# Forgetting attention, mLSTM and memory attention block with output layer norm

A Trainium2 kernel in Tile, and a series of changes to it. Each change is traced through the code, then its result is given.

The kernel handles 2048 tokens in four blocks of 512, two blocks per call of `half`. Each half projects the input with float32r matmuls on high and low parts, then runs memory attention over 256 entries, an mLSTM in chunks of 128 tokens, and six heads of causal attention with forget gates. Attention is split in two: `att_max` finds row maxima for an item, and `att_sum` for the item in `pend` follows one item later with the exponentials and the product with the values. The high parts of keys and queries sit in fixed buffers `KMB` and `QMB` handed out in rotation, other data sits in tagged tiles with a set number of slots, and intermediate results pass through DRAM scratch. The framework derives every wait from the reads and writes in code order; a last loop multiplies by `wo`, adds the scaled input and applies the layer norm.

## The kernel

This version passes the check below.

~~~python
import math
from contextlib import ExitStack
import numpy as np
import concourse.bass as bass
import concourse.tile as tile
from concourse import mybir
from concourse.masks import make_identity
from concourse._compat import with_exitstack
F32 = mybir.dt.float32
F32R = mybir.dt.float32r
BF16 = mybir.dt.bfloat16
AF = mybir.ActivationFunctionType
ALU = mybir.AluOpType
AX = mybir.AxisListType
PSUM = bass.MemoryType.PSUM
DRAM = bass.MemoryType.DRAM
P = 128
D = 1024
T = 2048
KT = D // P
BLK = 512
NBLK = T // BLK
FH, FD = 6, 64
LH, LD = 4, 96
LW = LH * LD
MH = 4
NMEM = 256
EPS = 1e-5
ALPHA = 2.0 ** 0.25
NEG = -1e30
KAPPA_INV = 4.0 * math.sqrt(LD)
O_FQ, O_FK, O_FV, O_FF, O_FZ = 0, 384, 768, 1152, 1158
O_MQ, O_MK, O_MV, O_MI, O_MF, O_MO, O_MZ = 1542, 1926, 2310, 2694, 2698, 2702, 3086
O_RQ, O_RZ = 3470, 3726
def _cols():
    r = lambda a, n: list(range(a, a + n))
    groups = [r(O_FF, 6) + r(O_MF, 4) + r(O_MI, 4) + r(O_RZ, 256)]
    groups += [r(O_RQ, 128), r(O_RQ + 128, 128)]
    groups += [r(O_MQ + 128 * j, 128) for j in range(3)]
    groups += [r(O_MK + 128 * j, 128) for j in range(3)]
    rows = r(O_MV, LW) + r(O_MO, LW) + r(O_MZ, LW)
    groups += [rows[288 * j:288 * (j + 1)] for j in range(4)]
    for p in range(FH // 2):
        for h in (2 * p, 2 * p + 1):
            groups.append(r(O_FQ + 64 * h, 64) + r(O_FK + 64 * h, 64))
        groups.append(r(O_FV + 128 * p, 128) + r(O_FZ + 128 * p, 128))
    return groups
GROUPS = _cols()
G_GATE, G_RQ, G_LQK, G_LROW, G_FOX = 0, 1, 3, 9, 13
MGROUPS = [list(range(0, 128)), list(range(128, 256)), list(range(256, 512))]
def _offsets(groups):
    off, o = [], 0
    for g in groups:
        off.append(o)
        o += KT * len(g)
    return off, o
W_OFF, W_TOT = _offsets(GROUPS)
M_OFF, M_TOT = _offsets(MGROUPS)
@with_exitstack
def kernel_body(ctx: ExitStack, tc: tile.TileContext, xt, x, wg, memt, wm, wo, cw, gb, ng, lg, lb, out):
    nc = tc.nc
    PE, ACT, DVE, POOL, SP = nc.tensor, nc.scalar, nc.vector, nc.gpsimd, nc.sync
    def pool(name, bufs, space=None):
        kw = {"space": space} if space is not None else {}
        return ctx.enter_context(tc.tile_pool(name=name, bufs=bufs, **kw))
    cp = pool("const", 1)
    sp = pool("sb", 2)
    pp = pool("ps", 1, PSUM)
    dp = pool("dram", 1, DRAM)
    BUFS = dict(x=16, raw=3, w=5, kb=5, qb=3, v=8, p=2, ph=2, pl=3, acc=2, ot=1, zs=4, tz=2, y=2,
                ta=6, cst=2, st=2, mx=2, pj=2, o=1, ms=1, sm=3, gs=6)
    n = [0]
    def sb(shape, dt, tag, name=None):
        n[0] += 1
        return sp.tile(shape, dt, tag=tag, name=f"{name or tag}_{n[0]}", bufs=BUFS[tag])
    def ps(tag):
        n[0] += 1
        return pp.tile([P, 512], F32, tag=tag, name=f"{tag}_{n[0]}", bufs=BUFS[tag])
    def const(shape, dt, name):
        return cp.tile(shape, dt, tag=name, name=name)
    def dram(shape, dt, name):
        return dp.tile(shape, dt, tag=name, name=name)
    mm = PE.matmul
    def dma(out, in_):
        fix = lambda a: a.bitcast(F32) if a.dtype == F32R else a
        SP.dma_start(out=fix(out), in_=fix(in_))
    ident = const([P, P], F32, "ident")
    make_identity(nc, ident)
    ident_r = const([P, P], F32R, "ident_r")
    DVE.tensor_copy(ident_r, ident)
    ident_b = const([P, P], BF16, "ident_b")
    DVE.tensor_copy(ident_b, ident)
    stack2 = const([P, 64], F32, "stack2")
    DVE.tensor_tensor(stack2, ident[:, 0:64], ident[:, 64:128], op=ALU.add)
    twos = const([P, 1], F32, "twos")
    POOL.memset(twos, 2.0)
    mrow_b = const([P, P], BF16, "mrow_b")
    POOL.memset(mrow_b, 0.0)
    POOL.affine_select(mrow_b, mrow_b, pattern=[[-1, P]], compare_op=ALU.is_ge, fill=NEG, base=0,
                       channel_multiplier=1)
    mcol_b = const([P, 2, P], BF16, "mcol_b")
    POOL.memset(mcol_b[:, 0, :], NEG)
    POOL.memset(mcol_b[:, 1, :], 0.0)
    POOL.affine_select(mcol_b[:, 1, :], mcol_b[:, 1, :], pattern=[[1, P]], compare_op=ALU.is_ge, fill=NEG,
                       base=0, channel_multiplier=-1)
    ones_c = const([FH, 1], F32, "ones_c")
    POOL.memset(ones_c, 1.0)
    mhalf = const([P, LH], F32, "mhalf")
    POOL.memset(mhalf, -0.5)
    gb_sb = const([P, 14], F32, "gb_sb")
    dma(out=gb_sb, in_=gb.partition_broadcast(P))
    ng_sb = const([P, LW], F32, "ng_sb")
    cw_sb = const([P, 6, 5], F32, "cw_sb")
    zero_r = const([2, NMEM], F32R, "zero_r")
    POOL.memset(zero_r.bitcast(F32), 0.0)
    tail = const([P, 6, 3], F32, "tail")
    POOL.memset(tail, 0.0)
    cc = const([FH, 1], F32, "ccarry")
    POOL.memset(cc, 0.0)
    mcar = const([LH, 1], F32, "mcarry")
    POOL.memset(mcar, 0.0)
    NKM, NQM = 5, 3
    KMB = [const([P, BLK], F32R, f"km{i}") for i in range(NKM)]
    QMB = [const([P, BLK], F32R, f"qm{i}") for i in range(NQM)]
    for t_ in KMB + QMB:
        POOL.memset(t_.bitcast(F32)[64:68, :], 1.0)
    rot = {"k": 0, "q": 0}
    def km_next():
        rot["k"] += 1
        return KMB[(rot["k"] - 1) % NKM]
    def qm_next():
        rot["q"] += 1
        return QMB[(rot["q"] - 1) % NQM]
    qk_scr = [dram([2 * LW, BLK], F32, f"qk_scr{b}") for b in range(NBLK)]
    row_scr = [dram([P, LH * 97 + 2 * LW], F32, f"row_scr{t}") for t in range(T // P)]
    c_scr = [dram([FH, 2, BLK], F32, f"c_scr{b}") for b in range(NBLK)]
    m_scr = [dram([LH, BLK], F32, f"m_scr{b}") for b in range(NBLK)]
    d_scr = [dram([LH, 4], F32, f"d_scr{b}") for b in range(NBLK)]
    y_scr = [dram([BLK, D], F32, f"y_scr{b}") for b in range(NBLK)]
    km_scr = {}
    kb_scr = {}
    v_scr = {}
    def split(raw, dst_hi, dst_lo):
        ACT.copy(dst_hi, raw)
        DVE.tensor_tensor(dst_lo, raw, dst_hi.bitcast(F32), op=ALU.subtract)
    def load_w(src, off, ncol):
        hi, lo = [], []
        nk = 8 if ncol == 128 else 4
        for k0 in range(0, KT, nk):
            raw = sb([P, 1152], F32, "raw")
            dma(out=raw[:, 0:nk * ncol], in_=src[:, off + k0 * ncol:off + (k0 + nk) * ncol])
            h = sb([P, 1152], F32R, "w", "wh")
            l = sb([P, 1152], F32R, "w", "wl")
            split(raw[:, 0:nk * ncol], h[:, 0:nk * ncol], l[:, 0:nk * ncol])
            hi.append(h)
            lo.append(l)
        def acc(part, k):
            t_ = (hi if part == 0 else lo)[k // nk]
            return t_[:, (k % nk) * ncol:(k % nk + 1) * ncol]
        return acc
    xs = {}
    def load_x(b):
        hi, lo = [], []
        for k0 in range(0, KT, 2):
            raw = sb([P, 1152], F32, "raw")
            dma(out=raw[:, 0:1024], in_=xt[b, :, k0 * BLK:(k0 + 2) * BLK])
            h = sb([P, 1024], F32R, "x", "xh")
            l = sb([P, 1024], F32R, "x", "xl")
            split(raw[:, 0:1024], h, l)
            hi.append(h)
            lo.append(l)
        xs[b] = lambda part, k: (hi if part == 0 else lo)[k // 2][:, (k % 2) * BLK:(k % 2 + 1) * BLK]
    PASSES = ((0, 0), (0, 1), (1, 0))
    def proj_cols(w, xa, nfree=BLK):
        t_ = ps("pj")
        for k in range(KT):
            for i, (a, b) in enumerate(PASSES):
                mm(t_[:, 0:nfree], w(a, k), xa(b, k), start=(k == 0 and i == 0), stop=(k == KT - 1 and i == 2))
        return t_
    def proj_rows(w, xa, c0, dst):
        for k in range(KT):
            for i, (a, b) in enumerate(PASSES):
                mm(dst, xa(a, k)[:, c0:c0 + P], w(b, k), start=(k == 0 and i == 0), stop=(k == KT - 1 and i == 2))
    def make_q(src):
        qm, qb = qm_next(), sb([P, BLK], F32R, "qb")
        ACT.activation(qm[0:64, :], src, AF.Copy, scale=0.125)
        DVE.scalar_tensor_tensor(qb[64:128, :], src, 0.125, qm[0:64, :].bitcast(F32), op0=ALU.mult,
                                 op1=ALU.subtract)
        dma(out=qb[0:64, :], in_=qm[0:64, :])
        return qm, qb
    def make_k(src, nk, lo_part):
        km, kb = km_next(), sb([P, BLK], F32R, "kb")
        ACT.copy(kb[64:128, 0:nk], src)
        if lo_part:
            ACT.copy(km[0:64, 0:nk], src)
            DVE.tensor_tensor(kb[0:64, 0:nk], src, km[0:64, 0:nk].bitcast(F32), op=ALU.subtract)
        else:
            DVE.tensor_tensor(kb[0:64, 0:nk], src, kb[64:128, 0:nk].bitcast(F32), op=ALU.subtract)
            dma(out=km[0:64, 0:nk], in_=kb[64:128, 0:nk])
        return km, kb
    def att_max(it):
        qm, ks, diag = it["qm"], it["ks"], it["diag"]
        npc = len(ks)
        m4 = sb([P, 4], F32, "sm", "m4")
        if not diag:
            km = ks[0][0]
            for s2 in range(2):
                t_ = ps("mx")
                for s in range(2):
                    mm(t_[:, s * 256:(s + 1) * 256], qm[0:64, (2 * s2 + s) * P:(2 * s2 + s + 1) * P],
                       km[0:64, 0:NMEM], start=True, stop=True)
                DVE.tensor_reduce(m4[:, 2 * s2:2 * s2 + 2], t_.rearrange("p (s k) -> p s k", s=2), axis=AX.X,
                                  op=ALU.max)
        else:
            mp = sb([P, 4, NBLK], F32, "sm", "mp")
            for s in range(4):
                for i, (km, kb, nk) in enumerate(ks):
                    dg = i == npc - 1
                    t_ = ps("mx")
                    ncol = (s + 1) * P if dg else BLK
                    w_ = max(256, ncol)
                    mm(t_[:, 0:w_], qm[0:66, s * P:(s + 1) * P], km[0:66, 0:w_], start=True, stop=not dg)
                    if dg:
                        mm(t_[:, s * P:(s + 1) * P], ident_b, mrow_b, start=False, stop=True)
                    DVE.reduce_max(mp[:, s, i:i + 1], t_[:, 0:ncol], axis=AX.X)
            if npc > 1:
                DVE.reduce_max(m4, mp[:, :, 0:npc], axis=AX.X)
            else:
                m4 = mp[:, :, 0]
        r8 = sb([P, 2, 4], F32R, "sm", "r8")
        DVE.tensor_scalar(r8[:, 0, :], m4, -1.0, None, op0=ALU.mult)
        DVE.scalar_tensor_tensor(r8[:, 1, :], m4, -1.0, r8[:, 0, :].bitcast(F32), op0=ALU.mult, op1=ALU.subtract)
        t_ = ps("ms")
        PE.transpose(t_.bitcast(F32R)[0:8, 0:P], r8.rearrange("p a b -> p (a b)"), ident_r)
        rr = sb([8, P], F32R, "sm", "rr")
        DVE.tensor_copy(rr, t_[0:8, 0:P])
        for i in range(2):
            dma(out=qm[66 + i:67 + i, :], in_=rr[4 * i:4 * i + 4, :])
    def att_sum(it):
        qm, qb, ks, diag, vget = it["qm"], it["qb"], it["ks"], it["diag"], it["v"]
        o = ps("o")
        chunks = []
        for i in reversed(range(len(ks))):
            km, kb, nk = ks[i]
            dg = diag and i == len(ks) - 1
            for j in range(nk // P):
                chunks.append((km, kb, j, i, min(j * P, 256) if dg else 0, dg))
        hold = diag and len(ks) == 1
        acc = None
        for ci, (km, kb, j, i, q0, dg) in enumerate(chunks):
            nq = BLK - q0
            last = ci == len(chunks) - 1
            st = ps("st")
            kc = slice(j * P, (j + 1) * P)
            mm(st[:, 0:nq], km[0:68, kc], qm[0:68, q0:BLK], start=True, stop=False)
            if dg and j < 3:
                mm(st[:, 0:P], ident_b, mcol_b[:, 1, :], start=False, stop=False)
            elif dg:
                mm(st[:, 0:256], ident_b, mcol_b.rearrange("p a b -> p (a b)"), start=False, stop=False)
            mm(st[:, 0:nq], kb[:, kc], qb[:, q0:BLK], start=False, stop=True)
            p_ = sb([P, BLK], F32, "acc" if ci == 0 else "p")
            ph = sb([P, BLK], F32R, "ph")
            pl = sb([P, BLK], F32R, "pl")
            ACT.activation(p_[:, 0:nq], st[:, 0:nq], AF.Exp)
            ACT.copy(ph[:, 0:nq], p_[:, 0:nq])
            DVE.tensor_tensor(pl[:, 0:nq], p_[:, 0:nq], ph[:, 0:nq].bitcast(F32), op=ALU.subtract)
            v_ = vget(i, j)
            mm(o[:, q0:BLK], v_, ph[:, 0:nq], start=(ci == 0), stop=False)
            if hold and ci == 0:
                held = (v_, pl)
            else:
                mm(o[:, q0:BLK], v_, pl[:, 0:nq], start=False, stop=last and not hold)
            if ci == 0:
                acc = p_
            else:
                POOL.tensor_tensor(acc[:, q0:BLK], acc[:, q0:BLK], p_[:, 0:nq], op=ALU.add)
        if hold:
            mm(o, held[0], held[1], start=False, stop=True)
        ot = sb([P, BLK], F32, "ot")
        ACT.copy(ot, o)
        t_ = ps("ms")
        for s in range(4):
            mm(t_[:, s * 64:(s + 1) * 64], ot[:, s * P:(s + 1) * P], stack2, start=True, stop=True)
        for s in range(4):
            mm(t_[:, 256 + s:257 + s], acc[:, s * P:(s + 1) * P], twos, start=True, stop=True)
        rec = sb([P, 4], F32, "sm", "rec")
        DVE.reciprocal(rec, t_[:, 256:260])
        yt = it["y"]
        DVE.tensor_tensor(yt, t_[:, 0:256].rearrange("p (s d) -> p s d", s=4),
                          rec.unsqueeze(2).broadcast_to([P, 4, 64]), op=ALU.mult)
        DVE.tensor_tensor(yt, yt, it["zs"], op=ALU.mult)
    def put_y(b, col, ytile, w_):
        dma(out=y_scr[b][:, col:col + w_].rearrange("(s p) c -> p s c", p=P), in_=ytile)
    def gates(hf, g14):
        f10 = g14[:, :, 0:10]
        def small(name):
            return sb([P, 8, 10], F32, "gs", name)
        nx, ax, e, z2, h_ = (small(s) for s in ("nx", "ax", "e", "z2", "hh"))
        z = ax
        DVE.tensor_scalar(nx, f10, 0.0, None, op0=ALU.min)
        DVE.scalar_tensor_tensor(ax, f10, -1.0, f10, op0=ALU.mult, op1=ALU.max)
        ACT.activation(e, ax, AF.Exp, scale=-1.0)
        DVE.tensor_scalar(z, e, 2.0, None, op0=ALU.add)
        DVE.reciprocal(z2, z)
        DVE.tensor_tensor(z, e, z2, op=ALU.mult)
        DVE.tensor_tensor(z2, z, z, op=ALU.mult)
        DVE.tensor_scalar(h_, z2, 1.0 / 17.0, None, op0=ALU.mult)
        for d_ in (15, 13, 11, 9, 7, 5, 3):
            DVE.scalar_tensor_tensor(h_, h_, 1.0 / d_, z2, op0=ALU.add, op1=ALU.mult)
        DVE.scalar_tensor_tensor(h_, h_, 1.0, z, op0=ALU.add, op1=ALU.mult)
        res = []
        lsps = []
        for bi in range(2):
            lsp = sb([P, 4, 68], F32, "tz", "lsp")
            bs = slice(4 * bi, 4 * bi + 4)
            POOL.memset(lsp, 0.0)
            DVE.scalar_tensor_tensor(lsp[:, :, 0:6], h_[:, bs, 0:6], -2.0, nx[:, bs, 0:6], op0=ALU.mult, op1=ALU.add)
            DVE.scalar_tensor_tensor(lsp[:, :, 32:36], h_[:, bs, 6:10], -2.0, nx[:, bs, 6:10], op0=ALU.mult,
                                     op1=ALU.add)
            DVE.tensor_copy(lsp[:, :, 64:68], g14[:, bs, 10:14])
            lsps.append(lsp)
        for bi in range(2):
            b = 2 * hf + bi
            lsp = lsps[bi]
            t_ = ps("ms")
            for s in range(4):
                PE.transpose(t_[0:68, s * P:(s + 1) * P], lsp[:, s, :], ident)
            crow = sb([FH, BLK], F32, "ta", "crow")
            DVE.tensor_tensor_scan(crow, ones_c.broadcast_to([FH, BLK]), t_[0:6, :], cc, op0=ALU.mult, op1=ALU.add)
            DVE.tensor_copy(cc, crow[:, BLK - 1:BLK])
            nch = sb([FH, BLK], F32R, "ta", "nch")
            ncl = sb([FH, BLK], F32R, "ta", "ncl")
            DVE.tensor_scalar(nch, crow, -1.0, None, op0=ALU.mult)
            DVE.scalar_tensor_tensor(ncl, crow, -1.0, nch.bitcast(F32), op0=ALU.mult, op1=ALU.subtract)
            dma(out=c_scr[b][:, 0, :], in_=nch)
            dma(out=c_scr[b][:, 1, :], in_=ncl)
            v3 = lambda a: a.rearrange("p (c t) -> p c t", t=P)
            ends = lambda a: v3(a)[:, :, P - 1:P]
            bc = lambda a: a.broadcast_to([LH, 4, P])
            qrow = sb([P, BLK], F32, "ta", "qrow")
            POOL.memset(qrow, 0.0)
            lf = sb([LH, BLK], F32, "ta", "lf")
            ACT.copy(lf, t_[32:36, :])
            br = sb([LH, BLK], F32, "ta", "br")
            for s in range(4):
                cs = slice(s * P, (s + 1) * P)
                DVE.tensor_tensor_scan(br[:, cs], ones_c[0:LH].broadcast_to([LH, P]), lf[:, cs], 0.0, op0=ALU.mult,
                                       op1=ALU.add)
            ii = lf
            ACT.copy(ii, t_[64:68, :])
            ar = qrow[0:4, :]
            DVE.tensor_tensor(ar, ii, br, op=ALU.subtract)
            ml = lf
            for s in range(4):
                cs = slice(s * P, (s + 1) * P)
                DVE.tensor_tensor_scan(ml[:, cs], ar[:, cs], ar[:, cs], -3e38, op0=ALU.max, op1=ALU.max)
            mc = sb([LH, 5, 1], F32, "sm", "mc")
            DVE.tensor_copy(mc[:, 0, :], mcar)
            DVE.tensor_tensor_scan(mc[:, 1:5, 0], ends(ml)[:, :, 0], ends(br)[:, :, 0], mc[:, 0, :], op0=ALU.max,
                                   op1=ALU.add)
            DVE.tensor_copy(mcar, mc[:, 4, :])
            mt = ml
            DVE.tensor_tensor(v3(mt), v3(ml), bc(mc[:, 0:4, :]), op=ALU.max)
            DVE.tensor_tensor(v3(qrow[32:36, :]), bc(mc[:, 0:4, :]), v3(mt), op=ALU.subtract)
            DVE.scalar_tensor_tensor(qrow[64:68, :], br, -1.0, mt, op0=ALU.mult, op1=ALU.subtract)
            DVE.tensor_tensor(v3(qrow[96:100, :]), v3(ar), bc(ends(mt)), op=ALU.subtract)
            nm = br
            DVE.tensor_scalar(nm, mt, -1.0, None, op0=ALU.mult)
            dma(out=m_scr[b][:, :], in_=nm)
            de = sb([LH, 4], F32, "sm", "de")
            DVE.tensor_tensor(de, mc[:, 0:4, 0], ends(mt)[:, :, 0], op=ALU.subtract)
            ACT.activation(de, de, AF.Exp)
            dma(out=d_scr[b][:, :], in_=de)
            t2 = ps("ms")
            for s in range(4):
                PE.transpose(t2[:, s * P:(s + 1) * P], qrow[:, s * P:(s + 1) * P], ident)
            t2v = t2.rearrange("p (s q c) -> p s q c", s=4, q=4)
            acol = cp.tile([P, 4, 4], F32, tag=f"acol{b % 2}", name=f"acol{b}")
            exq = cp.tile([P, 4, 3, 4], F32, tag=f"exq{b % 2}", name=f"exq{b}")
            DVE.tensor_copy(acol, t2v[:, :, 0, 0:4])
            ACT.activation(exq, t2v[:, :, 1:4, 0:4], AF.Exp)
            dec = cp.tile([P, LH, 4], F32, tag=f"dec{b % 2}", name=f"dec{b}")
            dma(out=dec.rearrange("p h c -> p (h c)"),
                         in_=d_scr[b].rearrange("h c -> (h c)").unsqueeze(0).broadcast_to([P, LH * 4]))
            res.append((acol, exq, dec))
        return res
    cstate = [None]
    c0 = sb([LD, LH, 97], F32, "cst")
    POOL.memset(c0, 0.0)
    cstate[0] = c0
    def ml_cols(j, b, w):
        t_ = proj_cols(w, xs[b])
        u = sb([P, 516], F32, "ta", "u")
        DVE.tensor_copy(u[:, 0:3], tail[:, j, :])
        ACT.copy(u[:, 3:515], t_)
        DVE.tensor_copy(tail[:, j, :], u[:, 512:515])
        v_ = sb([P, 516], F32, "ta", "cv")
        ACT.activation(v_[:, 0:512], t_, AF.Identity, scale=cw_sb[:, j, 3:4], bias=cw_sb[:, j, 4:5])
        for i in range(3):
            DVE.scalar_tensor_tensor(v_[:, 0:512], u[:, i:i + 512], cw_sb[:, j, i:i + 1], v_[:, 0:512], op0=ALU.mult,
                                     op1=ALU.add)
        ACT.activation(u[:, 0:512], v_[:, 0:512], AF.Tanh, scale=0.5)
        DVE.scalar_tensor_tensor(v_[:, 0:512], u[:, 0:512], 1.0, v_[:, 0:512], op0=ALU.add, op1=ALU.mult)
        dma(out=qk_scr[b][j * P:(j + 1) * P, :], in_=v_[:, 0:512])
    def ml_rows(g, tt, w):
        b, s = tt // 4, tt % 4
        t_ = ps("pj")
        proj_rows(w, xs[b], s * P, t_[:, 0:288])
        lo_, hi_ = 288 * g, 288 * (g + 1)
        stg = sb([P, 292], F32, "tz", "stg")
        a, e = max(lo_, 0), min(hi_, LW)
        if a < e:
            nh = (e - a) // LD
            h0 = a // LD
            vv = stg[:, 0:nh * 97].rearrange("p (h e) -> p h e", e=97)
            POOL.memset(vv[:, :, 96:97], 1.0)
            ACT.copy(vv[:, :, 0:96], t_[:, 0:nh * LD].rearrange("p (h e) -> p h e", e=LD))
            dma(out=row_scr[tt][:, h0 * 97:(h0 + nh) * 97], in_=stg[:, 0:nh * 97])
        a, e = max(lo_, LW), min(hi_, 2 * LW)
        if a < e:
            c = slice(a - lo_, e - lo_)
            o_ = sb([P, 292], F32, "tz", "stg")
            ACT.activation(o_[:, 0:e - a], t_[:, c], AF.Tanh, scale=0.5)
            DVE.tensor_scalar(o_[:, 0:e - a], o_[:, 0:e - a], 0.5, 0.5, op0=ALU.mult, op1=ALU.add)
            dma(out=row_scr[tt][:, 388 + a - LW:388 + e - LW], in_=o_[:, 0:e - a])
        a, e = max(lo_, 2 * LW), min(hi_, 3 * LW)
        if a < e:
            c = slice(a - lo_, e - lo_)
            o_ = sb([P, 292], F32, "tz", "stg")
            ACT.activation(o_[:, 0:e - a], t_[:, c], AF.Tanh, scale=0.5)
            DVE.scalar_tensor_tensor(o_[:, 0:e - a], o_[:, 0:e - a], 1.0, t_[:, c], op0=ALU.add, op1=ALU.mult)
            dma(out=row_scr[tt][:, 772 + a - 2 * LW:772 + e - 2 * LW], in_=o_[:, 0:e - a])
    def ml_chunk(tt, cols):
        b, s = tt // 4, tt % 4
        acol, exq, dec = cols
        qk = sb([LD, 8, P], F32, "raw", "qk")
        dma(out=qk, in_=qk_scr[b][:, s * P:(s + 1) * P].rearrange("(m d) t -> d m t", d=LD))
        rw = sb([P, 1156], F32, "raw", "rows")
        dma(out=rw, in_=row_scr[tt][:, :])
        dd = sb([P, LH, P], F32, "ta", "dd")
        dma(out=dd, in_=m_scr[b][:, s * P:(s + 1) * P].unsqueeze(0).broadcast_to([P, LH, P]))
        vv = rw[:, 0:388].rearrange("p (h e) -> p h e", e=97)
        so = rw[:, 388:772].rearrange("p (h e) -> p h e", e=LD)
        gz = rw[:, 772:1156]
        for h in range(LH):
            ACT.activation(dd[:, h, :], dd[:, h, :], AF.Exp, bias=acol[:, s, h:h + 1])
        POOL.affine_select(dd, dd, pattern=[[0, LH], [1, P]], compare_op=ALU.is_ge, fill=0.0, base=0,
                           channel_multiplier=-1)
        st = ps("st")
        for h in range(LH):
            mm(st[:, h * P:(h + 1) * P], qk[:, 4 + h, :], qk[:, h, :], start=True, stop=True)
        DVE.tensor_tensor(dd, st.rearrange("p (h t) -> p h t", h=LH), dd, op=ALU.mult)
        kt = ps("ms")
        for h in range(LH):
            PE.transpose(kt[:, h * LD:(h + 1) * LD], qk[:, 4 + h, :], ident[0:LD, 0:LD])
        kr = sb([P, LH, LD], F32, "ta", "kr")
        ACT.copy(kr.rearrange("p h d -> p (h d)"), kt[:, 0:LW])
        vw = sb([P, LH, 97], F32, "ta", "vw")
        POOL.tensor_tensor(vw, vv, exq[:, s, 2, :].unsqueeze(2).broadcast_to([P, LH, 97]), op=ALU.mult)
        a1 = ps("mx")
        for h in range(LH):
            mm(a1[:, h * 97:(h + 1) * 97], dd[:, h, :], vv[:, h, :], start=True, stop=True)
        a2 = ps("mx")
        cs = cstate[0]
        for h in range(LH):
            mm(a2[:, h * 97:(h + 1) * 97], qk[:, h, :], cs[:, h, :], start=True, stop=True)
        a3 = ps("ms")
        for h in range(LH):
            mm(a3[0:LD, h * 97:(h + 1) * 97], kr[:, h, :], vw[:, h, :], start=True, stop=True)
        cn = sb([LD, LH, 97], F32, "cst")
        for h in range(LH):
            DVE.scalar_tensor_tensor(cn[:, h, :], cs[:, h, :], dec[0:LD, h, s:s + 1], a3[0:LD, h * 97:(h + 1) * 97],
                                     op0=ALU.mult, op1=ALU.add)
        cstate[0] = cn
        nd = sb([P, LH, 97], F32, "ta", "nd")
        ACT.copy(nd.rearrange("p h e -> p (h e)"), a1[:, 0:388])
        for h in range(LH):
            DVE.scalar_tensor_tensor(nd[:, h, :], a2[:, h * 97:(h + 1) * 97], exq[:, s, 0, h:h + 1], nd[:, h, :],
                                     op0=ALU.mult, op1=ALU.add)
        ab = sb([P, LH, 1], F32, "sm", "ab")
        DVE.scalar_tensor_tensor(ab, nd[:, :, 96:97], -1.0, nd[:, :, 96:97], op0=ALU.mult, op1=ALU.max)
        rc = sb([P, LH, 1], F32, "sm", "rc")
        DVE.scalar_tensor_tensor(ab, exq[:, s, 1, :].unsqueeze(2), KAPPA_INV, ab, op0=ALU.mult, op1=ALU.max)
        DVE.reciprocal(rc, ab)
        st6 = sb([P, LH, 6], F32, "sm", "st6")
        mv = sb([P, LH, 2], F32, "sm", "mv")
        hg = so
        for h in range(LH):
            DVE.scalar_tensor_tensor(hg[:, h, :], nd[:, h, 0:LD], rc[:, h, :], so[:, h, :], op0=ALU.mult, op1=ALU.mult)
            DVE.bn_stats(st6[:, h, :], hg[:, h, :])
        for h in range(LH):
            DVE.bn_aggr(mv[:, h, :], st6[:, h, :])
        rs = sb([P, LH], F32, "sm", "rs")
        DVE.tensor_scalar(rs, mv[:, :, 1], EPS, 4.0, op0=ALU.add, op1=ALU.mult)
        rs2 = sb([P, LH], F32, "sm", "rs2")
        POOL.tensor_tensor(rs2, rs, mhalf, op=ALU.pow)
        POOL.tensor_tensor(gz, gz, ng_sb, op=ALU.mult)
        for h in range(LH):
            DVE.tensor_scalar(hg[:, h, :], hg[:, h, :], mv[:, h, 0:1], rs2[:, h:h + 1], op0=ALU.subtract,
                              op1=ALU.mult)
        yl = sb([P, LW], F32, "y", "yl")
        DVE.tensor_tensor(yl, hg.rearrange("p h e -> p (h e)"), gz, op=ALU.mult)
        dma(out=y_scr[b][s * P:(s + 1) * P, LW:2 * LW], in_=yl)
    def mem_setup():
        mh, ml_ = [], []
        for k0 in range(0, KT, 4):
            mraw = sb([P, 1152], F32, "raw")
            dma(out=mraw[:, 0:1024], in_=memt[:, k0 * NMEM:(k0 + 4) * NMEM])
            h = sb([P, 1024], F32R, "x", "mh")
            l = sb([P, 1024], F32R, "x", "mlo")
            split(mraw[:, 0:1024], h, l)
            mh.append(h)
            ml_.append(l)
        xa = lambda part, k: (mh if part == 0 else ml_)[k // 4][:, (k % 4) * NMEM:(k % 4 + 1) * NMEM]
        res = []
        for g in range(2):
            w = load_w(wm, M_OFF[g], 128)
            t_ = proj_cols(w, xa, NMEM)
            for hh in range(2):
                km, kb = make_k(t_[64 * hh:64 * hh + 64, 0:NMEM], NMEM, hh == 0)
                dma(out=km[64:66, 0:NMEM], in_=zero_r)
                h = 2 * g + hh
                km_scr["m", h] = dram([66, NMEM], F32, f"mkm{h}")
                kb_scr["m", h] = dram([P, NMEM], F32, f"mkb{h}")
                dma(out=km_scr["m", h][:, :], in_=km[0:66, 0:NMEM])
                dma(out=kb_scr["m", h][:, :], in_=kb[:, 0:NMEM])
                res.append((km, kb))
        w = load_w(wm, M_OFF[2], 256)
        t_ = ps("pj")
        for c in range(2):
            proj_rows(w, xa, c * P, t_[:, c * 256:(c + 1) * 256])
        vt = []
        for g in range(2):
            v_ = sb([P, 2, 2, P], F32R, "v")
            src = t_.rearrange("p (c g h d) -> p g c h d", c=2, g=2, h=2)[:, g]
            ACT.copy(v_[:, :, :, 0:64], src)
            DVE.tensor_tensor(v_[:, :, :, 64:128], src, v_[:, :, :, 0:64].bitcast(F32), op=ALU.subtract)
            v_scr["m", g] = dram([P, 512], F32, f"mv{g}")
            dma(out=v_scr["m", g][:, :], in_=v_.rearrange("p a b c -> p (a b c)"))
            vt.append(v_)
        return res, vt
    def mem_reload():
        res, vt = [], []
        for h in range(MH):
            km, kb = km_next(), sb([P, BLK], F32R, "kb")
            dma(out=km[0:66, 0:NMEM], in_=km_scr["m", h][:, :])
            dma(out=kb[:, 0:NMEM], in_=kb_scr["m", h][:, :])
            res.append((km, kb))
        for g in range(2):
            v_ = sb([P, 2, 2, P], F32R, "v")
            dma(out=v_.rearrange("p a b c -> p (a b c)"), in_=v_scr["m", g][:, :])
            vt.append(v_)
        return res, vt
    pend = []
    def push(it):
        att_max(it)
        pend.append(it)
        while len(pend) > 1:
            flush1()
    def flush1():
        it = pend.pop(0)
        att_sum(it)
        if it["done"] is not None:
            it["done"]()
    def flush():
        while pend:
            flush1()
    def gate_rows(src, dst, tz):
        ACT.activation(tz, src, AF.Tanh, scale=0.5)
        DVE.scalar_tensor_tensor(dst, tz, 1.0, src, op0=ALU.add, op1=ALU.mult)
    first = [True]
    def half(hf):
        b0 = 2 * hf
        mk, mvt = mem_setup() if hf == 0 else mem_reload()
        wgate = None
        for b in (b0, b0 + 1):
            load_x(b)
            if wgate is None:
                wgate = load_w(wg, W_OFF[G_GATE], len(GROUPS[G_GATE]))
        if first[0]:
            dma(out=ng_sb, in_=ng.partition_broadcast(P))
            dma(out=cw_sb, in_=cw.rearrange("p (j c) -> p j c", j=6))
            first[0] = False
        g14 = sb([P, 8, 14], F32, "gs", "g14")
        mz = {}
        for bi in range(2):
            for g in range(2):
                mz[bi, g] = sb([P, 4, P], F32, "zs")
            for s in range(4):
                t_ = ps("pj")
                proj_rows(wgate, xs[b0 + bi], s * P, t_[:, 0:270])
                DVE.tensor_tensor(g14[:, 4 * bi + s, :], t_[:, 0:14], gb_sb, op=ALU.add)
                tz = sb([P, 256], F32, "tz")
                ACT.activation(tz, t_[:, 14:270], AF.Tanh, scale=0.5)
                for g in range(2):
                    DVE.scalar_tensor_tensor(mz[bi, g][:, s, :], tz[:, g * P:(g + 1) * P], 1.0,
                                             t_[:, 14 + g * P:14 + (g + 1) * P], op0=ALU.add, op1=ALU.mult)
        cols = gates(hf, g14)
        wq = [load_w(wg, W_OFF[G_RQ + g], 128) for g in range(2)]
        for g in range(2):
            for bi in range(2):
                t_ = proj_cols(wq[g], xs[b0 + bi])
                yt = sb([P, 4, P], F32, "y")
                for hh in range(2):
                    qm, qb = make_q(t_[64 * hh:64 * hh + 64, :])
                    km, kb = mk[2 * g + hh]
                    push(dict(qm=qm, qb=qb, ks=[(km, kb, NMEM)], diag=False,
                              v=lambda i, j, hh=hh, g=g: mvt[g][:, j, hh, :],
                              y=yt[:, :, hh * 64:hh * 64 + 64], zs=mz[bi, g][:, :, hh * 64:hh * 64 + 64],
                              done=(lambda b=b0 + bi, g=g, yt=yt: put_y(b, 768 + 128 * g, yt, 128)) if hh else None))
        for j in range(6):
            w = load_w(wg, W_OFF[G_LQK + j], 128)
            for bi in range(2):
                ml_cols(j, b0 + bi, w)
        flush()
        for g in range(4):
            w = load_w(wg, W_OFF[G_LROW + g], 288)
            for tt in range(8):
                ml_rows(g, 8 * hf + tt, w)
        chunk = [0]
        def next_chunk():
            if chunk[0] < 8:
                ml_chunk(8 * hf + chunk[0], cols[chunk[0] // 4])
                chunk[0] += 1
        for pr in range(FH // 2):
            gi = G_FOX + 3 * pr
            w = load_w(wg, W_OFF[gi + 2], 256)
            vt, zs = [], []
            for bi in range(2):
                z_ = sb([P, 4, P], F32, "zs")
                zs.append(z_)
                for s2 in range(2):
                    t_ = ps("pj")
                    for s in range(2):
                        proj_rows(w, xs[b0 + bi], (2 * s2 + s) * P, t_[:, s * 256:(s + 1) * 256])
                    tv = t_.rearrange("p (s c) -> p s c", s=2)
                    v_ = sb([P, 2, 2, P], F32R, "v")
                    src = tv[:, :, 0:128].rearrange("p s (h d) -> p s h d", h=2)
                    ACT.copy(v_[:, :, :, 0:64], src)
                    DVE.tensor_tensor(v_[:, :, :, 64:128], src, v_[:, :, :, 0:64].bitcast(F32), op=ALU.subtract)
                    vt.append(v_)
                    tz = sb([P, 2, P], F32, "tz")
                    gate_rows(tv[:, :, 128:256], z_[:, 2 * s2:2 * s2 + 2, :], tz)
            if hf == 0:
                for i, v_ in enumerate(vt):
                    v_scr[pr, i] = dram([P, 512], F32, f"v_scr{pr}_{i}")
                    dma(out=v_scr[pr, i][:, :], in_=v_.rearrange("p a b c -> p (a b c)"))
                vall = vt
            else:
                old = []
                for i in range(4):
                    v_ = sb([P, 2, 2, P], F32R, "v")
                    dma(out=v_.rearrange("p a b c -> p (a b c)"), in_=v_scr[pr, i][:, :])
                    old.append(v_)
                vall = old + vt
            ys = {}
            for hh in range(2):
                h = 2 * pr + hh
                w = load_w(wg, W_OFF[gi + hh], 128)
                ks = []
                if hf == 1:
                    flush()
                    for b in range(2):
                        km, kb = km_next(), sb([P, BLK], F32R, "kb")
                        dma(out=km[0:66, :], in_=km_scr[h, b][:, :])
                        dma(out=kb, in_=kb_scr[h, b][:, :])
                        ks.append((km, kb, BLK))
                for bi in range(2):
                    b = b0 + bi
                    t_ = proj_cols(w, xs[b])
                    qm, qb = make_q(t_[0:64, :])
                    km, kb = make_k(t_[64:128, :], BLK, False)
                    dma(out=km[64:66, :], in_=c_scr[b][h])
                    if hf == 0:
                        km_scr[h, b] = dram([66, BLK], F32, f"km_scr{h}_{b}")
                        kb_scr[h, b] = dram([P, BLK], F32, f"kb_scr{h}_{b}")
                        dma(out=km_scr[h, b][:, :], in_=km[0:66, :])
                        dma(out=kb_scr[h, b][:, :], in_=kb)
                    ks = ks + [(km, kb, BLK)]
                    if hh == 0:
                        ys[bi] = sb([P, 4, P], F32, "y")
                    push(dict(qm=qm, qb=qb, ks=list(ks), diag=True,
                              v=lambda i, j, hh=hh, va=vall: va[2 * i + j // 2][:, j % 2, hh, :],
                              y=ys[bi][:, :, hh * 64:hh * 64 + 64], zs=zs[bi][:, :, hh * 64:hh * 64 + 64],
                              done=(lambda b=b, pr=pr, yt=ys[bi]: put_y(b, 128 * pr, yt, 128)) if hh else None))
                next_chunk()
                if h % 3 == 2:
                    next_chunk()
        flush()
        while chunk[0] < 8:
            next_chunk()
    half(0)
    half(1)
    lg_sb = sb([P, 1152], F32, "raw", "lg")[:, 0:D]
    lb_sb = sb([P, 1152], F32, "raw", "lb")[:, 0:D]
    dma(out=lg_sb, in_=lg.partition_broadcast(P))
    dma(out=lb_sb, in_=lb.partition_broadcast(P))
    wh, wl = [], []
    for k in range(KT):
        raw = sb([P, 1152], F32, "w", "wraw")
        dma(out=raw[:, 0:D], in_=wo[:, k * D:(k + 1) * D])
        h = sb([P, 1024], F32R, "x", "woh")
        l = sb([P, 1024], F32R, "x", "wol")
        split(raw[:, 0:D], h, l)
        wh.append(h)
        wl.append(l)
    for tt in range(T // P):
        yr = sb([P, 1152], F32, "w", "yr")
        dma(out=yr[:, 0:D], in_=y_scr[tt // 4][(tt % 4) * P:(tt % 4 + 1) * P, :])
        xr = sb([P, 1152], F32, "w", "xr")
        dma(out=xr[:, 0:D], in_=x[tt * P:(tt + 1) * P, :])
        yh = [sb([P, 4, P], F32R, "ph", "yh") for _ in range(2)]
        yl = [sb([P, 4, P], F32R, "pl", "ylo") for _ in range(2)]
        for g in range(2):
            t_ = ps("st")
            for k in range(4):
                PE.transpose(t_[:, k * P:(k + 1) * P], yr[:, (4 * g + k) * P:(4 * g + k + 1) * P], ident)
            tv = t_.rearrange("p (k t) -> p k t", k=4)
            ACT.copy(yh[g], tv)
            DVE.tensor_tensor(yl[g], tv, yh[g].bitcast(F32), op=ALU.subtract)
        ya = lambda part, k: (yh if part == 0 else yl)[k // 4][:, k % 4, :]
        st = sb([P, 2, 6], F32, "sm", "lst")
        zz = xr[:, 0:D]
        for g in range(2):
            t_ = ps("pj")
            cs = slice(g * 512, (g + 1) * 512)
            for k in range(KT):
                for i, (a, b) in enumerate(PASSES):
                    mm(t_, ya(a, k), (wh if b == 0 else wl)[k][:, cs], start=(k == 0 and i == 0),
                       stop=(k == KT - 1 and i == 2))
            DVE.scalar_tensor_tensor(zz[:, cs], zz[:, cs], ALPHA, t_, op0=ALU.mult, op1=ALU.add)
            DVE.bn_stats(st[:, g, :], zz[:, cs])
        mv = sb([P, 2], F32, "sm", "lmv")
        DVE.bn_aggr(mv, st.rearrange("p a b -> p (a b)"))
        va = sb([P, 1], F32, "sm", "lva")
        DVE.tensor_scalar(va, mv[:, 1:2], EPS, None, op0=ALU.add)
        rs = sb([P, 1], F32, "sm", "lrs")
        POOL.tensor_tensor(rs, va, mhalf[:, 0:1], op=ALU.pow)
        DVE.tensor_scalar(zz, zz, mv[:, 0:1], rs, op0=ALU.subtract, op1=ALU.mult)
        POOL.tensor_tensor(zz, zz, lg_sb, op=ALU.mult)
        POOL.tensor_tensor(zz, zz, lb_sb, op=ALU.add)
        dma(out=out[tt * P:(tt + 1) * P, :], in_=zz)
def _layout(inputs):
    f = lambda n: np.asarray(inputs[n])
    x = f("x")[0]
    a = {}
    a["xt"] = np.ascontiguousarray(x.reshape(NBLK, BLK, KT, P).transpose(0, 3, 2, 1)).reshape(NBLK, P, KT * BLK)
    a["x"] = np.ascontiguousarray(x)
    w = f("w_in")[0].reshape(KT, P, -1)
    a["wg"] = np.concatenate([w[:, :, g].transpose(1, 0, 2).reshape(P, -1) for g in GROUPS], axis=1)
    a["memt"] = np.ascontiguousarray(f("mem")[0].reshape(NMEM, KT, P).transpose(2, 1, 0)).reshape(P, KT * NMEM)
    wm = f("w_mem_kv")[0].reshape(KT, P, -1)
    a["wm"] = np.concatenate([wm[:, :, g].transpose(1, 0, 2).reshape(P, -1) for g in MGROUPS], axis=1)
    a["wo"] = np.ascontiguousarray(f("w_out")[0].reshape(KT, P, D).transpose(1, 0, 2)).reshape(P, KT * D)
    cw = np.concatenate([f("mlstm_conv_w")[0], f("mlstm_conv_b")], axis=0)
    a["cw"] = np.ascontiguousarray(cw.reshape(5, 6, P).transpose(2, 1, 0)).reshape(P, 30)
    a["gb"] = np.concatenate([f("fox_f_bias")[0], f("mlstm_f_bias")[0], f("mlstm_i_bias")[0]])
    a["ng"] = np.ascontiguousarray(f("mlstm_norm_g")[0])
    a["lg"] = np.ascontiguousarray(f("ln_g")[0])
    a["lb"] = np.ascontiguousarray(f("ln_b")[0])
    return a
_INS = ["xt", "x", "wg", "memt", "wm", "wo", "cw", "gb", "ng", "lg", "lb"]
def kernel(**inputs):
    import concourse.bacc as _bacc
    from concourse.bass_utils import run_bass_kernel_spmd as _run
    laid = _layout(inputs)
    nc = _bacc.Bacc("TRN2", target_bir_lowering=False, num_devices=1)
    arrays, args = {}, []
    for name in _INS:
        arr = np.ascontiguousarray(laid[name])
        arrays[f"in_{name}_dram"] = arr
        args.append(nc.dram_tensor(f"in_{name}_dram", arr.shape, mybir.dt.from_np(arr.dtype),
                                   kind="ExternalInput").ap())
    args.append(nc.dram_tensor("out_0_dram", (T, D), F32, kind="ExternalOutput").ap())
    with tile.TileContext(nc) as tc:
        kernel_body(tc, *args)
    r = _run(nc, [arrays], core_ids=[0])
    return r.results[0]["out_0_dram"].reshape(1, T, D)
~~~

## The check

Each version is built for the chip and then run in the instruction-level simulator with its race detector on. The run must end, and the outputs must be finite and agree with the reference within bounds. A version can fail by a data race (a PSUM bank conflict among them), a semaphore race, a deadlock, NaN or inf, wrong values, a read of memory that it has not written, or a refusal by the build. The simulator fills memory that was never written with NaN and refuses most reads of bytes that still belong to an earlier tile. Tile gives a tile its slot at its first write; tiles of one tag take their slots in the order in which the code first writes them, while other ready work may be reordered; a deadlock over slots is found when the kernel is built.

## Change 1, to the kernel above

~~~diff
--- before.py
+++ after.py
@@ -568,7 +568,23 @@
     def gate_rows(src, dst, tz):
         ACT.activation(tz, src, AF.Tanh, scale=0.5)
         DVE.scalar_tensor_tensor(dst, tz, 1.0, src, op0=ALU.add, op1=ALU.mult)
-    first = [True]
+    fill = []
+    cols = {}
+    def lcol_group(hf, j):
+        w = load_w(wg, W_OFF[G_LQK + j], 128)
+        for bi in range(2):
+            ml_cols(j, 2 * hf + bi, w)
+    def lrow_group(hf, g):
+        w = load_w(wg, W_OFF[G_LROW + g], 288)
+        for tt in range(8):
+            ml_rows(g, 8 * hf + tt, w)
+    credit = [0.0]
+    def spend(amount):
+        credit[0] += amount
+        while fill and credit[0] >= fill[0][0]:
+            cost, fn = fill.pop(0)
+            credit[0] -= cost
+            fn()
     def half(hf):
         b0 = 2 * hf
         mk, mvt = mem_setup() if hf == 0 else mem_reload()
@@ -577,10 +593,9 @@
             load_x(b)
             if wgate is None:
                 wgate = load_w(wg, W_OFF[G_GATE], len(GROUPS[G_GATE]))
-        if first[0]:
+        if hf == 0:
             dma(out=ng_sb, in_=ng.partition_broadcast(P))
             dma(out=cw_sb, in_=cw.rearrange("p (j c) -> p j c", j=6))
-            first[0] = False
         g14 = sb([P, 8, 14], F32, "gs", "g14")
         mz = {}
         for bi in range(2):
@@ -595,11 +610,14 @@
                 for g in range(2):
                     DVE.scalar_tensor_tensor(mz[bi, g][:, s, :], tz[:, g * P:(g + 1) * P], 1.0,
                                              t_[:, 14 + g * P:14 + (g + 1) * P], op0=ALU.add, op1=ALU.mult)
-        cols = gates(hf, g14)
-        wq = [load_w(wg, W_OFF[G_RQ + g], 128) for g in range(2)]
+        cols[hf] = gates(hf, g14)
+        fill.extend([(FC, lambda j=j: lcol_group(hf, j)) for j in range(6)])
+        fill.extend([(FR, lambda g=g: lrow_group(hf, g)) for g in range(4)])
+        fill.extend([(FM, lambda c=c: ml_chunk(8 * hf + c, cols[hf][c // 4])) for c in range(8)])
         for g in range(2):
+            w = load_w(wg, W_OFF[G_RQ + g], 128)
             for bi in range(2):
-                t_ = proj_cols(wq[g], xs[b0 + bi])
+                t_ = proj_cols(w, xs[b0 + bi])
                 yt = sb([P, 4, P], F32, "y")
                 for hh in range(2):
                     qm, qb = make_q(t_[64 * hh:64 * hh + 64, :])
@@ -608,20 +626,7 @@
                               v=lambda i, j, hh=hh, g=g: mvt[g][:, j, hh, :],
                               y=yt[:, :, hh * 64:hh * 64 + 64], zs=mz[bi, g][:, :, hh * 64:hh * 64 + 64],
                               done=(lambda b=b0 + bi, g=g, yt=yt: put_y(b, 768 + 128 * g, yt, 128)) if hh else None))
-        for j in range(6):
-            w = load_w(wg, W_OFF[G_LQK + j], 128)
-            for bi in range(2):
-                ml_cols(j, b0 + bi, w)
-        flush()
-        for g in range(4):
-            w = load_w(wg, W_OFF[G_LROW + g], 288)
-            for tt in range(8):
-                ml_rows(g, 8 * hf + tt, w)
-        chunk = [0]
-        def next_chunk():
-            if chunk[0] < 8:
-                ml_chunk(8 * hf + chunk[0], cols[chunk[0] // 4])
-                chunk[0] += 1
+            spend(WM)
         for pr in range(FH // 2):
             gi = G_FOX + 3 * pr
             w = load_w(wg, W_OFF[gi + 2], 256)
@@ -683,14 +688,16 @@
                               v=lambda i, j, hh=hh, va=vall: va[2 * i + j // 2][:, j % 2, hh, :],
                               y=ys[bi][:, :, hh * 64:hh * 64 + 64], zs=zs[bi][:, :, hh * 64:hh * 64 + 64],
                               done=(lambda b=b, pr=pr, yt=ys[bi]: put_y(b, 128 * pr, yt, 128)) if hh else None))
-                next_chunk()
-                if h % 3 == 2:
-                    next_chunk()
+                spend(WF[hf])
+        if hf == 0:
+            spend(sum(c for c, f_ in fill[:-8]))
         flush()
-        while chunk[0] < 8:
-            next_chunk()
+    FC, FR, FM = 10.0, 23.0, 4.0
+    WM = 20.0
+    WF = (22.0, 30.0)
     half(0)
     half(1)
+    spend(1e9)
     lg_sb = sb([P, 1152], F32, "raw", "lg")[:, 0:D]
     lb_sb = sb([P, 1152], F32, "raw", "lb")[:, 0:D]
     dma(out=lg_sb, in_=lg.partition_broadcast(P))
~~~

The change puts the mLSTM projections and `ml_chunk` calls into a `fill` queue drained by `spend`, letting chunks run past their half, and loads the `G_RQ` weights one at a time. Two things are to be checked: whether `acol`, `exq` and `dec` slots are free of queued readers when the second `gates` call writes them, and whether every projection reaches `qk_scr` and `row_scr` before its `ml_chunk`.

`half(0)` earns 2 × 20 + 6 × 22 = 172 credits. The ten projection groups cost 60 + 92 = 152, so the remaining 20 pay five chunks at 4. Three entries are left, `fill[:-8]` is empty, and chunks 5, 6 and 7 wait for `half(1)`. They read `cols[0][1]`, the tiles of tags `acol1`, `exq1` and `dec1`, one slot each.

In `half(1)`, `gates` for block 3 runs `DVE.tensor_copy(acol, t2v[:, :, 0, 0:4])` into tag `acol1`. The code issues the old tile's last reader, chunk 7, only at the next `spend(WM)`. Until the copy runs, `t2` keeps the single `ms` slot. Behind it in `ms` order stand the transpose of `att_max` and chunk 5's `kt`. Without `kt`, chunk 5's `kr` is not written, and the `dd` tiles of chunks 6 and 7 follow `kr` in `ta` order. Their reads of `acol` never happen, so `acol1` is never freed: the circle is closed.

The second place holds. `fill.pop(0)` takes every column and row group of a half before that half's chunks.

Verdict: it deadlocks.

Result: the version deadlocked.

~~~text
DeadlockException: Deadlock detected!
Tile kb_1483_7798 (needed by I-7800, InstDMACopy from kernel.py::86) is waiting for a slot of tag 'kb' of pool 'sb' (bufs=5); all of that tag's slots are held by kb_1130_6070, kb_1131_6073, kb_1132_6076, kb_1133_6079, kb_1482_7795.
Tile rows_1305_6879 (needed by I-6880, InstDMACopy from kernel.py::86) is waiting for a slot of tag 'raw' of pool 'sb' (bufs=3); all of that tag's slots are held by qk_1285_6794, qk_1304_6877, rows_1286_6796.
Tile acol3_6524 (needed by I-6526, InstTensorCopy from kernel.py::380) is waiting for a slot of tag 'acol1' of pool 'const' (bufs=1); all of that tag's slots are held by acol1_781.
Tile ms_1224_6578 (needed by I-6579, InstMatmult from kernel.py::234) is waiting for a slot of tag 'ms' of pool 'ps' (bufs=1); all of that tag's slots are held by ms_1213_6519.
[cut]
~~~

## Change 2, to the kernel above

~~~diff
--- before.py
+++ after.py
@@ -491,7 +491,7 @@
         for h in range(LH):
             DVE.bn_aggr(mv[:, h, :], st6[:, h, :])
         rs = sb([P, LH], F32, "sm", "rs")
-        DVE.tensor_scalar(rs, mv[:, :, 1], EPS, 4.0, op0=ALU.add, op1=ALU.mult)
+        DVE.tensor_scalar(rs, mv[:, :, 1], EPS, None, op0=ALU.add)
         rs2 = sb([P, LH], F32, "sm", "rs2")
         POOL.tensor_tensor(rs2, rs, mhalf, op=ALU.pow)
         POOL.tensor_tensor(gz, gz, ng_sb, op=ALU.mult)
@@ -596,6 +596,7 @@
                     DVE.scalar_tensor_tensor(mz[bi, g][:, s, :], tz[:, g * P:(g + 1) * P], 1.0,
                                              t_[:, 14 + g * P:14 + (g + 1) * P], op0=ALU.add, op1=ALU.mult)
         cols = gates(hf, g14)
+        mk, mvt = mem_setup() if hf == 0 else mem_reload()
         wq = [load_w(wg, W_OFF[G_RQ + g], 128) for g in range(2)]
         for g in range(2):
             for bi in range(2):
@@ -659,7 +660,6 @@
                 w = load_w(wg, W_OFF[gi + hh], 128)
                 ks = []
                 if hf == 1:
-                    flush()
                     for b in range(2):
                         km, kb = km_next(), sb([P, BLK], F32R, "kb")
                         dma(out=km[0:66, :], in_=km_scr[h, b][:, :])
~~~

The change drops the factor 4.0 from `rs`, calls `mem_setup` or `mem_reload` again after `gates`, and removes the `flush()` before the second half's key reloads. Two things are to be checked: whether the `x` tag has slots for the second `mem_setup` while `xs` is still needed, and whether no `KMB` buffer that the pending item still reads in `att_sum` is overwritten by the reloads.

`load_x` writes four `xh` and four `xl` tiles per block, so two blocks fill all 16 `x` slots. Their last reader is the projection of head 5. The second `mem_setup` stands before that projection and wants four more `x` tiles for `mh` and `mlo`.

Its weights go into `w`, with five slots. The two 128-column groups take two tiles each, and the 256-column group, loaded in two parts, wants four. After five the slots are full, and none is freed, because `proj_cols(w, xa, NMEM)` and the rows after it read `mh`. The weights for `wq`, `ml_cols`, `ml_rows` and the heads come later in `w` order, so none of the projections after `gates` that read `xs` can run. `mh` waits for `xs`, `xs` for later weights, those for the memory weights, and these for `mh`.

The second place is a fault too. In `half(1)` the item pending between two heads holds four consecutive `KMB` buffers of five; the two reloads take the fifth and then the item's first before `att_sum` is issued, so it would meet another head's keys. The build finds the slot deadlock first, so nothing runs.

Verdict: it deadlocks.

Result: the version deadlocked.

~~~text
DeadlockException: Deadlock detected!
Tile mh_108_789 (needed by I-791, InstTensorCopy from kernel.py::144) is waiting for a slot of tag 'x' of pool 'sb' (bufs=16); all of that tag's slots are held by xh_30_343, xh_33_349, xh_36_355, xh_39_361, xh_48_379, xh_51_385, xh_54_391, xh_57_397, xl_31_344, xl_34_350, xl_37_356, xl_40_362, xl_49_380, xl_52_386, xl_55_392, xl_58_398.
Tile raw_128_903 (needed by I-904, InstDMACopy from kernel.py::86) is waiting for a slot of tag 'raw' of pool 'sb' (bufs=3); all of that tag's slots are held by raw_107_787, raw_110_793, raw_125_897.
Tile wl_127_900 (needed by I-902, InstTensorTensor from kernel.py::145) is waiting for a slot of tag 'w' of pool 'sb' (bufs=5); all of that tag's slots are held by wh_114_801, wh_120_850, wh_126_899, wl_115_802, wl_121_851.
[cut]
~~~

## Change 3, to the kernel above

~~~diff
--- before.py
+++ after.py
@@ -375,11 +375,11 @@
             for s in range(4):
                 PE.transpose(t2[:, s * P:(s + 1) * P], qrow[:, s * P:(s + 1) * P], ident)
             t2v = t2.rearrange("p (s q c) -> p s q c", s=4, q=4)
-            acol = cp.tile([P, 4, 4], F32, tag=f"acol{b % 2}", name=f"acol{b}")
-            exq = cp.tile([P, 4, 3, 4], F32, tag=f"exq{b % 2}", name=f"exq{b}")
+            acol = cp.tile([P, 4, 4], F32, tag=f"acol{b}", name=f"acol{b}")
+            exq = cp.tile([P, 4, 3, 4], F32, tag=f"exq{b}", name=f"exq{b}")
             DVE.tensor_copy(acol, t2v[:, :, 0, 0:4])
             ACT.activation(exq, t2v[:, :, 1:4, 0:4], AF.Exp)
-            dec = cp.tile([P, LH, 4], F32, tag=f"dec{b % 2}", name=f"dec{b}")
+            dec = cp.tile([P, LH, 4], F32, tag=f"dec{b}", name=f"dec{b}")
             dma(out=dec.rearrange("p h c -> p (h c)"),
                          in_=d_scr[b].rearrange("h c -> (h c)").unsqueeze(0).broadcast_to([P, LH * 4]))
             res.append((acol, exq, dec))
~~~

The change gives `acol`, `exq` and `dec` a separate `const` tag for each of the four blocks instead of sharing tags by `b % 2`. Two things are to be checked: whether the added tiles fit in the SBUF left over by the `const` and `sb` pools, and whether each block's `acol`, `exq` and `dec` keep their values until that block's last `ml_chunk`.

Per partition, rounded up to 32 bytes, a block's set is `acol` 64, `exq` 192 and `dec` 64, together 320 bytes. `KMB` and `QMB` take 8 × 2048 = 16384 bytes, and the other named constants 5312. With two sets `const` needs 22336 bytes, with four 22976.

The `sb` tags need, in bytes: `x` 65536, `w` 23040, `v` 16384, `raw` 3 × 4640, `ta` 6 × 2080, `kb` 10240, `zs` 8192, `qb` and `pl` 6144 each, `p`, `ph`, `acc` and `y` 4096 each, `cst` 3136, `gs` 2688, `tz` 2368, `ot` 2048 and `sm` 1536. The sum is 190240. The Trainium skill's page "SBUF — State Buffer" gives 224 KiB less 16 KiB of descriptor scratch, which is 212992 bytes. The unchanged kernel uses 212576 of them, so 416 are spare at most. The change adds 640 and asks for 213216.

The second place holds: each tag receives one tile, written once by `gates`, and nothing else claims its slot. The `sb` pool does not fit beside the larger `const` pool.

Verdict: the build refuses it.

Result: the version was refused by the build.

~~~text
ValueError: Not enough space for pool "sb" with 185.78125 kb per partition, max_allocated=0 in MemoryType.SB. There was 185.40625 kb per partition left
  Pool allocated at kernel.py:65
  line 776, in kernel: kernel_body(tc, *args)
~~~

## Change 4, to the kernel above

~~~diff
--- before.py
+++ after.py
@@ -67,7 +67,7 @@
     sp = pool("sb", 2)
     pp = pool("ps", 1, PSUM)
     dp = pool("dram", 1, DRAM)
-    BUFS = dict(x=16, raw=3, w=5, kb=5, qb=3, v=8, p=2, ph=2, pl=3, acc=2, ot=1, zs=4, tz=2, y=2,
+    BUFS = dict(x=16, raw=3, w=5, kb=5, qb=3, v=8, p=2, ph=2, pl=3, acc=2, zs=4, tz=2, y=2,
                 ta=6, cst=2, st=2, mx=2, pj=2, o=1, ms=1, sm=3, gs=6)
     n = [0]
     def sb(shape, dt, tag, name=None):
@@ -276,7 +276,7 @@
                 POOL.tensor_tensor(acc[:, q0:BLK], acc[:, q0:BLK], p_[:, 0:nq], op=ALU.add)
         if hold:
             mm(o, held[0], held[1], start=False, stop=True)
-        ot = sb([P, BLK], F32, "ot")
+        ot = sb([P, BLK], F32, "ta", "ot")
         ACT.copy(ot, o)
         t_ = ps("ms")
         for s in range(4):
@@ -375,11 +375,11 @@
             for s in range(4):
                 PE.transpose(t2[:, s * P:(s + 1) * P], qrow[:, s * P:(s + 1) * P], ident)
             t2v = t2.rearrange("p (s q c) -> p s q c", s=4, q=4)
-            acol = cp.tile([P, 4, 4], F32, tag=f"acol{b % 2}", name=f"acol{b}")
-            exq = cp.tile([P, 4, 3, 4], F32, tag=f"exq{b % 2}", name=f"exq{b}")
+            acol = cp.tile([P, 4, 4], F32, tag=f"acol{b}", name=f"acol{b}")
+            exq = cp.tile([P, 4, 3, 4], F32, tag=f"exq{b}", name=f"exq{b}")
             DVE.tensor_copy(acol, t2v[:, :, 0, 0:4])
             ACT.activation(exq, t2v[:, :, 1:4, 0:4], AF.Exp)
-            dec = cp.tile([P, LH, 4], F32, tag=f"dec{b % 2}", name=f"dec{b}")
+            dec = cp.tile([P, LH, 4], F32, tag=f"dec{b}", name=f"dec{b}")
             dma(out=dec.rearrange("p h c -> p (h c)"),
                          in_=d_scr[b].rearrange("h c -> (h c)").unsqueeze(0).broadcast_to([P, LH * 4]))
             res.append((acol, exq, dec))
@@ -568,7 +568,23 @@
     def gate_rows(src, dst, tz):
         ACT.activation(tz, src, AF.Tanh, scale=0.5)
         DVE.scalar_tensor_tensor(dst, tz, 1.0, src, op0=ALU.add, op1=ALU.mult)
-    first = [True]
+    fill = []
+    cols = {}
+    def lcol_group(hf, j):
+        w = load_w(wg, W_OFF[G_LQK + j], 128)
+        for bi in range(2):
+            ml_cols(j, 2 * hf + bi, w)
+    def lrow_group(hf, g):
+        w = load_w(wg, W_OFF[G_LROW + g], 288)
+        for tt in range(8):
+            ml_rows(g, 8 * hf + tt, w)
+    credit = [0.0]
+    def spend(amount):
+        credit[0] += amount
+        while fill and credit[0] >= fill[0][0]:
+            cost, fn = fill.pop(0)
+            credit[0] -= cost
+            fn()
     def half(hf):
         b0 = 2 * hf
         mk, mvt = mem_setup() if hf == 0 else mem_reload()
@@ -577,10 +593,9 @@
             load_x(b)
             if wgate is None:
                 wgate = load_w(wg, W_OFF[G_GATE], len(GROUPS[G_GATE]))
-        if first[0]:
+        if hf == 0:
             dma(out=ng_sb, in_=ng.partition_broadcast(P))
             dma(out=cw_sb, in_=cw.rearrange("p (j c) -> p j c", j=6))
-            first[0] = False
         g14 = sb([P, 8, 14], F32, "gs", "g14")
         mz = {}
         for bi in range(2):
@@ -595,11 +610,14 @@
                 for g in range(2):
                     DVE.scalar_tensor_tensor(mz[bi, g][:, s, :], tz[:, g * P:(g + 1) * P], 1.0,
                                              t_[:, 14 + g * P:14 + (g + 1) * P], op0=ALU.add, op1=ALU.mult)
-        cols = gates(hf, g14)
-        wq = [load_w(wg, W_OFF[G_RQ + g], 128) for g in range(2)]
+        cols[hf] = gates(hf, g14)
+        fill.extend([(FC, lambda j=j: lcol_group(hf, j)) for j in range(6)])
+        fill.extend([(FR, lambda g=g: lrow_group(hf, g)) for g in range(4)])
+        fill.extend([(FM, lambda c=c: ml_chunk(8 * hf + c, cols[hf][c // 4])) for c in range(8)])
         for g in range(2):
+            w = load_w(wg, W_OFF[G_RQ + g], 128)
             for bi in range(2):
-                t_ = proj_cols(wq[g], xs[b0 + bi])
+                t_ = proj_cols(w, xs[b0 + bi])
                 yt = sb([P, 4, P], F32, "y")
                 for hh in range(2):
                     qm, qb = make_q(t_[64 * hh:64 * hh + 64, :])
@@ -608,20 +626,7 @@
                               v=lambda i, j, hh=hh, g=g: mvt[g][:, j, hh, :],
                               y=yt[:, :, hh * 64:hh * 64 + 64], zs=mz[bi, g][:, :, hh * 64:hh * 64 + 64],
                               done=(lambda b=b0 + bi, g=g, yt=yt: put_y(b, 768 + 128 * g, yt, 128)) if hh else None))
-        for j in range(6):
-            w = load_w(wg, W_OFF[G_LQK + j], 128)
-            for bi in range(2):
-                ml_cols(j, b0 + bi, w)
-        flush()
-        for g in range(4):
-            w = load_w(wg, W_OFF[G_LROW + g], 288)
-            for tt in range(8):
-                ml_rows(g, 8 * hf + tt, w)
-        chunk = [0]
-        def next_chunk():
-            if chunk[0] < 8:
-                ml_chunk(8 * hf + chunk[0], cols[chunk[0] // 4])
-                chunk[0] += 1
+            spend(WM)
         for pr in range(FH // 2):
             gi = G_FOX + 3 * pr
             w = load_w(wg, W_OFF[gi + 2], 256)
@@ -683,14 +688,16 @@
                               v=lambda i, j, hh=hh, va=vall: va[2 * i + j // 2][:, j % 2, hh, :],
                               y=ys[bi][:, :, hh * 64:hh * 64 + 64], zs=zs[bi][:, :, hh * 64:hh * 64 + 64],
                               done=(lambda b=b, pr=pr, yt=ys[bi]: put_y(b, 128 * pr, yt, 128)) if hh else None))
-                next_chunk()
-                if h % 3 == 2:
-                    next_chunk()
+                spend(WF[hf])
+        if hf == 0:
+            spend(sum(c for c, f_ in fill[:-8]))
         flush()
-        while chunk[0] < 8:
-            next_chunk()
+    FC, FR, FM = 10.0, 23.0, 4.0
+    WM = 20.0
+    WF = (22.0, 30.0)
     half(0)
     half(1)
+    spend(1e9)
     lg_sb = sb([P, 1152], F32, "raw", "lg")[:, 0:D]
     lb_sb = sb([P, 1152], F32, "raw", "lb")[:, 0:D]
     dma(out=lg_sb, in_=lg.partition_broadcast(P))
~~~

The change queues the mLSTM work in `fill` for `spend` to drain, tags `acol`, `exq` and `dec` per block, loads `G_RQ` weights singly, and moves `ot` into `ta`. Two things are to be checked: whether `ta` slots always free up for `ot` among the tiles of `gates`, `ml_cols` and `ml_chunk`, and whether chunks deferred past `half(0)` still find their own block's `acol`, `exq` and `dec`.

Every `ta` tile is read only inside the call that writes it: `crow` to `br` in `gates`, `u` and `cv` in `ml_cols`, `dd`, `kr`, `vw` and `nd` in `ml_chunk`. None of these calls has more than six such tiles in use at once, and each call stands whole in the code, before or after an `att_sum`. When `ot` is due, all readers of earlier `ta` tiles precede it and none of them needs `ot`. Its own readers, the four `stack2` matmuls, follow directly and free the slot. Dropping the `ot` tag gives back 2048 bytes per partition, more than the 640 that the new `const` tags take.

`half(0)` earns 2 × 20 + 6 × 22 = 172 credits: 152 pay all ten projection groups, so no queued work needs `xs` of blocks 0 and 1 later, and 20 pay five chunks. Chunks 5 to 7 run in `half(1)` and read `cols[0][1]`, the tags `acol1`, `exq1` and `dec1`. The second `gates` writes only tags ending in 2 and 3. `fill.pop(0)` keeps the chunk order, so `cstate` passes on correctly. Each `spend` stands after the last projection from the current `w`, and at most one `y` tile is then part-written, so the queued work gets its `w` and `y` slots.

Verdict: it passes the check.

Result: the version passed the check.

## Change 5, on top of change 4

~~~diff
--- before.py
+++ after.py
@@ -626,7 +626,7 @@
                               v=lambda i, j, hh=hh, g=g: mvt[g][:, j, hh, :],
                               y=yt[:, :, hh * 64:hh * 64 + 64], zs=mz[bi, g][:, :, hh * 64:hh * 64 + 64],
                               done=(lambda b=b0 + bi, g=g, yt=yt: put_y(b, 768 + 128 * g, yt, 128)) if hh else None))
-            spend(WM)
+                    spend(WM)
         for pr in range(FH // 2):
             gi = G_FOX + 3 * pr
             w = load_w(wg, W_OFF[gi + 2], 256)
~~~

The change moves `spend(WM)` into the `hh` loop of the memory attention, so queued work is drained after every head rather than once per group. Two things are to be checked: whether the five `w` slots hold the group's `w`, still needed for `bi = 1`, beside the tiles of `lrow_group`, and whether the projection `t_` in `pj` stays intact for the second head while `ml_cols` and `ml_rows` use `pj`.

With `spend(WM)` in the `hh` loop, group 0 calls it four times. Three calls pay the six column groups at 10, and the fourth leaves 20. Group 1's first call, at `bi = 0`, `hh = 0`, makes 40 and pays `lrow_group(0, 0)` at 23. Group 1's own `w`, one `wh` and one `wl`, is still to be read for `bi = 1`.

`load_w` with 288 columns has `nk = 4`, so it wants four `w` tiles. Two and four make six against five slots, and the last `wl` waits. `proj_rows` reads that tile from `k = 4` on, so the first two `ml_rows` tiles stay unfinished in both `pj` slots. `proj_cols(w, xs[b0 + bi])` for `bi = 1` needs a `pj` tile that comes after all eight of them. So `wl` waits for group 1's `w`, that waits for the projection, the projection for `pj`, and `pj` for `wl`.

The second place holds: `t_` keeps its `pj` slot until the second head's `make_q` has read it, and that read needs none of the blocked tiles.

Verdict: it deadlocks.

Result: the version deadlocked.

~~~text
DeadlockException: Deadlock detected!
Tile stg_267_1720 (needed by I-1721, InstMemset from kernel.py::416) is waiting for a slot of tag 'tz' of pool 'sb' (bufs=2); all of that tag's slots are held by stg_263_1662, stg_265_1691.
Tile raw_348_2294 (needed by I-2295, InstDMACopy from kernel.py::86) is waiting for a slot of tag 'raw' of pool 'sb' (bufs=3); all of that tag's slots are held by raw_259_1631, raw_297_1930, raw_300_1936.
Tile wl_261_1634 (needed by I-1636, InstTensorTensor from kernel.py::145) is waiting for a slot of tag 'w' of pool 'sb' (bufs=5); all of that tag's slots are held by wh_233_1533, wh_257_1627, wh_260_1633, wl_234_1534, wl_258_1628.
Tile pj_266_1695 (needed by I-1696, InstMatmult from kernel.py::183) is waiting for a slot of tag 'pj' of pool 'ps' (bufs=2); all of that tag's slots are held by pj_262_1637, pj_264_1666.
[cut]
~~~

## Change 6, on top of change 4

~~~diff
--- before.py
+++ after.py
@@ -626,7 +626,20 @@
                               v=lambda i, j, hh=hh, g=g: mvt[g][:, j, hh, :],
                               y=yt[:, :, hh * 64:hh * 64 + 64], zs=mz[bi, g][:, :, hh * 64:hh * 64 + 64],
                               done=(lambda b=b0 + bi, g=g, yt=yt: put_y(b, 768 + 128 * g, yt, 128)) if hh else None))
-            spend(WM)
+        for j in range(6):
+            w = load_w(wg, W_OFF[G_LQK + j], 128)
+            for bi in range(2):
+                ml_cols(j, b0 + bi, w)
+        flush()
+        for g in range(4):
+            w = load_w(wg, W_OFF[G_LROW + g], 288)
+            for tt in range(8):
+                ml_rows(g, 8 * hf + tt, w)
+        chunk = [0]
+        def next_chunk():
+            if chunk[0] < 8:
+                ml_chunk(8 * hf + chunk[0], cols[chunk[0] // 4])
+                chunk[0] += 1
         for pr in range(FH // 2):
             gi = G_FOX + 3 * pr
             w = load_w(wg, W_OFF[gi + 2], 256)
~~~

The change replaces `spend(WM)` with direct `ml_cols` and `ml_rows` loops, a `flush()` and an uncalled `next_chunk`, while `fill` still receives the same groups. Two things are to be checked: whether `tail` holds the preceding block's last three columns at every `ml_cols` run, and whether `qk_scr` and `row_scr` hold correct values whenever a queued `ml_chunk` reads them.

`ml_cols` copies `tail[:, j, :]` into `u[:, 0:3]` and then stores the block's last three columns back. In `half(0)` the direct loop runs blocks 0 and 1, so `tail` starts at zero and ends with block 1's columns. `fill` still holds six column groups, and the first three heads pay for them: 22, 24 and 26 credits buy two each. `lcol_group(0, j)` then runs block 0 again, now with block 1's last columns in `tail`. In `half(1)` the repeat starts block 2 with block 3's columns in the same way.

The repeat also runs `dma(out=qk_scr[b][j * P:(j + 1) * P, :], in_=v_[:, 0:512])`, so the first three columns of `qk_scr[0]` are replaced by a convolution that takes in tokens 1021 to 1023. No chunk has read them yet: `fill` keeps all eight behind the column and row groups, and `next_chunk` is never called. `row_scr` gets equal values twice, since `ml_rows` carries no state.

`ml_chunk(0, ...)` therefore takes false queries and keys for tokens 0 to 2, so the output is wrong from token 0.

Verdict: it gives wrong values.

Result: the version gave wrong values.

~~~text
output 0 (1, 2048, 1024): relative error 6.611e-02 (under 2e-2 is asked for); farthest at (0, 0, 788): -115.72261810302734 for 135.40196228027344
~~~
